# A change to a kernel

A Trainium2 kernel in Tile. Each change is traced through the code before it is run; then its result is given, and at the end why.

## The inputs

From the reference program:

~~~python
D_MODEL = 1024
BATCH = 1
SEQ = 1024
DEPTH = 1
HEAD_DIM = 64
RET_HEADS = 8
ATTN_HEADS = 8
ATTN_KV_HEADS = 2
ATTN_GROUP = ATTN_HEADS // ATTN_KV_HEADS
RET_WIDTH = RET_HEADS * HEAD_DIM
ATTN_WIDTH = ATTN_HEADS * HEAD_DIM
KV_WIDTH = ATTN_KV_HEADS * HEAD_DIM
MIX_WIDTH = RET_WIDTH + ATTN_WIDTH
IN_PROJ_WIDTH = 4 * RET_WIDTH + ATTN_WIDTH + 2 * KV_WIDTH
CHUNK = 128
WINDOW = 128
BLOCK = 128
PLE_DIM = 256
FFN_HIDDEN = ((8 * D_MODEL + 767) // 768) * 256
ALPHA = (2.0 * DEPTH) ** 0.25
BETA = (8.0 * DEPTH) ** -0.25
LN_EPS = 1e-5
GN_EPS = 1e-5
NEG_INF = -1e30
kernel_name = "hybrid_retention_swa_deepnorm_encoder"
_drawn_inputs = setup_inputs
def setup_inputs(seed: int = 0) -> dict:
    key = jax.random.key(seed)
    ks = jax.random.split(key, 18)
    nrm = lambda k, shape, scale: jax.random.normal(k, shape, jnp.float32) * scale
    base_log2 = -5.0 - jnp.arange(RET_HEADS, dtype=jnp.float32)
    return {
        "x": nrm(ks[0], (BATCH, SEQ, D_MODEL), 1.0),
        "p": nrm(ks[1], (DEPTH, BATCH, SEQ, PLE_DIM), 1.0),
        "w_in": nrm(ks[2], (DEPTH, D_MODEL, IN_PROJ_WIDTH), D_MODEL ** -0.5),
        "ret_decay_fwd": base_log2[None] + nrm(ks[3], (DEPTH, RET_HEADS), 0.1),
        "ret_decay_bwd": base_log2[None] + nrm(ks[4], (DEPTH, RET_HEADS), 0.1),
        "ret_gn_gain": 1.0 + nrm(ks[5], (DEPTH, RET_WIDTH), 0.02),
        "attn_sink": nrm(ks[6], (DEPTH, ATTN_HEADS), 0.5),
        "w_out": nrm(ks[7], (DEPTH, MIX_WIDTH, D_MODEL), BETA * MIX_WIDTH ** -0.5),
        "ln1_gain": 1.0 + nrm(ks[8], (DEPTH, D_MODEL), 0.02),
        "ln1_bias": nrm(ks[9], (DEPTH, D_MODEL), 0.02),
        "w_ffn_gate": nrm(ks[10], (DEPTH, D_MODEL, FFN_HIDDEN), D_MODEL ** -0.5),
        "w_ffn_up": nrm(ks[11], (DEPTH, D_MODEL, FFN_HIDDEN), D_MODEL ** -0.5),
        "w_ffn_down": nrm(ks[12], (DEPTH, FFN_HIDDEN, D_MODEL), BETA * FFN_HIDDEN ** -0.5),
        "w_ple_proj": nrm(ks[13], (DEPTH, PLE_DIM, D_MODEL), BETA * PLE_DIM ** -0.5),
        "w_ple_gate": nrm(ks[14], (DEPTH, D_MODEL, D_MODEL), D_MODEL ** -0.5),
        "ln2_gain": 1.0 + nrm(ks[15], (DEPTH, D_MODEL), 0.02),
        "ln2_bias": nrm(ks[16], (DEPTH, D_MODEL), 0.02),
    }
def setup_inputs(seed=0):
    import zlib
    import numpy as np
    out = dict(_drawn_inputs(seed))
    spreads = {}
    factors = {'ret_gn_gain': 8.0,
     'attn_sink': 8.0,
     'ln1_gain': 2.96,
     'ln1_bias': 2.809,
     'ln2_gain': 2.864,
     'ln2_bias': 2.858}
    for name, (base, spread) in spreads.items():
        noise = np.random.default_rng([zlib.crc32(name.encode()), seed]).standard_normal(out[name].shape)
        drawn = base * np.exp(spread * noise) if base else spread * noise
        out[name] = __import__('jax').numpy.asarray(drawn.astype(out[name].dtype))
    for name, factor in factors.items():
        out[name] = (out[name] * factor).astype(out[name].dtype)
    return out
~~~

## The kernel

This version passes the check below. Lines that stand in the diff are not repeated here, as marked.

~~~python
import concourse.bass as bass
import concourse.tile as tile
from concourse import mybir
F32 = mybir.dt.float32
F32R = mybir.dt.float32r
AF = mybir.ActivationFunctionType
ALU = mybir.AluOpType
AX = mybir.AxisListType
PSUM = bass.MemoryType.PSUM
P = 128
S = 1024
D = 1024
KT = D // P
NT = S // P
HF = 512
NPAIR = 4
HID = 2816
NHID = HID // P
ALPHA = 2.0 ** 0.25
EPS = 1e-5
# ... lines 21 to 28 stand in the diff
    act, dve, pool, pe, sp = nc.scalar, nc.vector, nc.gpsimd, nc.tensor, nc.sync
    import contextlib
    es = contextlib.ExitStack()
    ent = es.enter_context
    cp = ent(tc.tile_pool(name="cp", bufs=1))
    big = ent(tc.tile_pool(name="big", bufs=8))
    wp = ent(tc.tile_pool(name="wp", bufs=4))
    ps = ent(tc.tile_pool(name="ps", bufs=2, space=PSUM))
    uid = [0]
    def nm(s):
        uid[0] += 1
        return f"{s}{uid[0]}"
    def bank(tag, shape=(P, HF)):
        return ps.tile(list(shape), F32, tag=tag, name=nm("b" + tag))
    tags = ["mm", "s", "t", "o"]
    rot = [0]
    def anybank(shape=(P, HF)):
        rot[0] += 1
        return bank(tags[rot[0] % 4], shape)
    def split(raw, hi, lo):
        act.activation(hi, raw, AF.Copy)
        dve.tensor_tensor(lo, raw, hi.bitcast(F32), ALU.subtract)
    def mm3(o, lh, ll, rh, rl, start, stop):
        pe.matmul(o, lh, rh, start=start, stop=False)
        pe.matmul(o, lh, rl, start=False, stop=False)
        pe.matmul(o, ll, rh, start=False, stop=stop)
    last = {}
    def cmm(key, *args, **kw):
        ins = pe.matmul(*args, **kw)
        if key in last:
            tc.add_manual_dep(ins.ins, last[key], mybir.DependencyInfo(
                mybir.DependencyClass.NoSync, mybir.DependencyReason.DATA), reason="accumulation order")
        last[key] = ins.ins.name
    def rawt(w):
        return wp.tile([P, w], F32, tag="raw", bufs=2, name=nm("raw"))
    def unit(src, pl=None, tag="w", cut=1):
        r = rawt(HF)
        sp.dma_start(r, src)
        t = (pl or wp).tile([P, 2, HF], F32R, tag=tag, bufs=4, name=nm("w"))
        split(r, t[:, 0, :], t[:, 1, :])
        return t
    def unit2(src, pl=None, tag="w"):
        r = rawt(2 * HF)
        sp.dma_start(r, src)
        ts = []
        for i in range(2):
            t = (pl or wp).tile([P, 2, HF], F32R, tag=tag, bufs=4, name=nm("w"))
            split(r[:, i * HF:(i + 1) * HF], t[:, 0, :], t[:, 1, :])
            ts.append(t)
        return ts
    def big8(tag="H"):
        return big.tile([P, 2, S], F32R, tag=tag, name=nm("H"))
    bp = es.enter_context(contextlib.ExitStack())
# ... lines 82 to 108 stand in the diff
    skb = cp.tile([P, 8], F32, name="skb")
    sp.dma_start(skb, sink.partition_broadcast(P))
    gn = cp.tile([P, 4], F32, name="gn")
    sp.dma_start(gn, gng)
    rr = cp.tile([P, 24], F32, name="rr")
    sp.dma_start(rr[:, 0:16], dec_b.partition_broadcast(P))
    for h in range(2):
# ... lines 116 to 122 stand in the diff
    dve.tensor_scalar(m_, d_, 0.0, None, ALU.is_equal)
    dve.tensor_tensor(d_, d_, m_, ALU.subtract)
    dve.tensor_tensor(rr, rr, m_, ALU.subtract)
    dve.reciprocal(m_, d_)
    dve.tensor_tensor(rr, rr, m_, ALU.mult)
    lg = cp.tile([P, 24], F32, name="lg")
    dve.scalar_tensor_tensor(lg, rr, -1.0, t_, ALU.mult, ALU.mult)
    kd = cp.tile([P, 2, 8], F32, name="kd")
    act.activation(kd[:, 0, :], lg[:, 0:8], AF.Exp, scale=cst[:, C_KF:C_KF + 1])
# ... lines 132 to 167 stand in the diff
            sl = slice(h * HF, (h + 1) * HF)
            b = bank("mm")
            for kt in range(KT):
                c = slice((kt % 4) * P, (kt % 4 + 1) * P)
                wk = w[kt // 4]
                mm3(b, wk[:, 0, c], wk[:, 1, c], xs[kt][:, 0, sl], xs[kt][:, 1, sl], kt == 0, kt == KT - 1)
            evac(b, h)
    av = bt([P, NT, P], "av")
    def ev_av(b, h):
        tmp = bt([P, HF], "ym", 2)
        dve.tensor_copy(tmp, b)
        tb = bank("t", (P, 4, P))
        for j in range(4):
            pe.transpose(tb[:, j, :], tmp[:, j * P:(j + 1) * P], ident)
        act.activation(av[:, 4 * h:4 * h + 4, :], tb, AF.Copy)
    rv = bt([P, NT, HF], "rv")
    def proj_rv():
        wr = []
        for kt in range(KT):
            r = rawt(HF)
            sp.dma_start(r, w_rv[kt])
            t = big.tile([P, 2, HF], F32R, tag="A", name=nm("A"))
            split(r, t[:, 0, :], t[:, 1, :])
            wr.append(t)
        for t in range(NT):
            b = bank("mm")
            c = slice(t * P, (t + 1) * P)
            for kt in range(KT):
                mm3(b, xs[kt][:, 0, c], xs[kt][:, 1, c], wr[kt][:, 0, :], wr[kt][:, 1, :], kt == 0, kt == KT - 1)
            if t % 2:
                dve.tensor_copy(rv[:, t, :], b)
            else:
                act.activation(rv[:, t, :], b, AF.Copy)
    def retention_tables(i):
        qd = bt([P, 2, P], "qd")
        for d, c in ((0, C_QF), (1, C_QB)):
            act.activation(qd[:, d, :], cst[:, c:c + P], AF.Exp, scale=lg[:, 16 + 4 * d + i:17 + 4 * d + i])
        dt = bt([P, 2, P], "dt")
        for h in range(2):
            e = bt([P, 2, P], "sc", 3)
            act.activation(e[:, 0, :], cst[:, C_DP:C_DP + P], AF.Exp, scale=lg[:, 2 * i + h:2 * i + h + 1])
            act.activation(e[:, 1, :], cst[:, C_DN:C_DN + P], AF.Exp, scale=lg[:, 8 + 2 * i + h:9 + 2 * i + h])
            pool.tensor_tensor(e, e, cst[:, C_MF:C_MF + 2 * P].rearrange("p (a b) -> p a b", a=2), ALU.mult)
            pool.tensor_tensor(dt[:, h, :], e[:, 0, :], e[:, 1, :], ALU.add)
        return qd, dt
# ... lines 213 to 219 stand in the diff
                n = 4 * hh + j
                pe.transpose(tb[:, j, :], rk[:, n * P:(n + 1) * P], ident)
            kdec = bt([P, 2, 4, P], "kdec")
            for d in range(2):
                dve.tensor_tensor(
                    kdec[:, d].rearrange("p n (h e) -> p n h e", h=2),
                    tb.rearrange("p n (h e) -> p n h e", h=2),
                    kd[:, d, 2 * i:2 * i + 2].unsqueeze(1).unsqueeze(3).to_broadcast([P, 4, 2, 64]),
                    ALU.mult)
            for d in range(2):
                b = bank("t", (P, 4, P))
                js = [j for j in range(4) if 4 * hh + j != (7, 0)[d]]
                for j in js:
# ... lines 233 to 244 stand in the diff
            for h in range(2):
                b = bank("s", (P, 4, P))
                for j in range(4):
                    c = slice((4 * hh + j) * P, (4 * hh + j + 1) * P)
                    pe.matmul(b[:, j, :], rk[64 * h:64 * h + 64, c], rq[64 * h:64 * h + 64, c], start=True, stop=True)
                dve.tensor_tensor(pt[:, h], b, dt[:, h, :].unsqueeze(1).to_broadcast([P, 4, P]), ALU.mult)
            qq = bt([P, 2, 4, P], "qq")
            for d in range(2):
                dve.tensor_tensor(qq[:, d], rq[:, sl].rearrange("p (n c) -> p n c", n=4),
                                  qd[:, d, :].unsqueeze(1).to_broadcast([P, 4, P]), ALU.mult)
# ... lines 255 to 261 stand in the diff
                              start=start, stop=stop)
                if len(cr) == 2:
                    cmm(("r", i, hh), o[:, j, :], *cr[0], start=True, stop=False)
                    inner(0, False, False)
                    inner(1, False, False)
                    cmm(("r", i, hh), o[:, j, :], *cr[1], start=False, stop=True)
                else:
                    for h in range(2):
                        e = slice(64 * h, 64 * h + 64)
                        cmm(("r", i, hh), o[:, j, e], cr[0][0], cr[0][1][:, e], start=True, stop=False)
                        inner(h, False, True)
            og = o.rearrange("p n (h e) -> p (n h) e", h=2)
            sm = bt([P, 3, 8], "sm", 2)
# ... lines 275 to 376 stand in the diff
            g = ct([P, D], "ln", 2)
# ... lines 378 to 414 stand in the diff
            tb = anybank((P, 4, P))
            for j in range(4):
                k = 4 * q + j
# ... lines 418 to 455 stand in the diff
        wu = unit2(w_gu[j, 1], cpool, "u")
        at = big8()
        for h in range(2):
            sl = slice(h * HF, (h + 1) * HF)
            bb = []
            for w in (wg, wu):
                b = anybank()
                for kt in range(KT):
                    c = slice((kt % 4) * P, (kt % 4 + 1) * P)
                    wk = w[kt // 4]
                    mm3(b, wk[:, 0, c], wk[:, 1, c], hT[h][:, 0, kt, :], hT[h][:, 1, kt, :], kt == 0, kt == KT - 1)
                bb.append(b)
            sg = ct([P, HF], "sg", 2)
            act.activation(sg, bb[0], AF.Silu)
            dve.tensor_tensor(sg, sg, bb[1], ALU.mult)
            split(sg, at[:, 0, sl], at[:, 1, sl])
        return at
    def down_w(j):
        r = rawt(D)
        sp.dma_start(r, w_dn[j])
        t = big8()
        split(r, t[:, 0, :], t[:, 1, :])
        return t
    def down(ats, wds, last):
        n = len(ats)
        for t in range(NT):
            c = slice(t * P, (t + 1) * P)
            for h in range(2):
                sl = slice(h * HF, (h + 1) * HF)
                b = anybank()
                for k in range(n):
# ... lines 487 to 502 stand in the diff
    import numpy as np
    c = np.zeros((P, C_W), np.float32)
    s = np.arange(P, dtype=np.float32)[:, None]
    k = np.arange(P, dtype=np.float32)[None, :]
    c[:, C_ID:C_ID + P] = np.eye(P)
    c[:, C_DP:C_DP + P] = np.maximum(k - s, 0)
    c[:, C_DN:C_DN + P] = np.maximum(s - k, 0)
    c[:, C_MF:C_MF + P] = k >= s
    c[:, C_MB:C_MB + P] = k <= s
    c[:, C_BD:C_BD + P] = (k // 64) == (s // 64)
    c[:, C_QF:C_QF + P] = k + 1
    c[:, C_QB:C_QB + P] = P - k
    d = np.abs(np.arange(NKT, dtype=np.float32)[None, :] - P - s)
    c[:, C_BASE:C_BASE + NKT] = np.where(d <= P, -d, np.float32(-1e33))
# ... lines 517 to 523 stand in the diff
    import concourse.bacc as bacc
    from concourse.bass_utils import run_bass_kernel_spmd
    a = {k: np.asarray(v) for k, v in inputs.items()}
    w = a["w_in"][0]
    RQ, RK, RV, RG, AQ, AK, AV = 0, 512, 1024, 1536, 2048, 2560, 2688
    def cols(c, n=P):
        return w[:, c:c + n]
    def aqt(i):
        return np.concatenate([cols(AQ + 64 * i, 64), cols(AQ + 64 * (4 + i), 64)], axis=1)
    def mt(m):
        return m.reshape(KT, P, P).transpose(1, 0, 2).reshape(P, KT * P)
    x = a["x"][0]
    wo = a["w_out"][0]
    rows = []
    for i in range(4):
        rows.append(wo[i * P:(i + 1) * P])
        rows.append(np.concatenate([wo[512 + 64 * i:576 + 64 * i], wo[768 + 64 * i:832 + 64 * i]], axis=0))
    mts = [mt(cols(AV))]
    for i in range(1, 4):
        mts += [mt(cols(RK + i * P)), mt(cols(RQ + i * P)), mt(aqt(i))]
    mts += [mt(cols(RG + i * P)) for i in range(4)]
    wg, wu = a["w_ffn_gate"][0], a["w_ffn_up"][0]
    df, db = a["ret_decay_fwd"][0], a["ret_decay_bwd"][0]
    sk = a["attn_sink"][0]
    arrays = {
        "xT": x.T.reshape(KT, P, S),
        "xn": x.reshape(NT, P, 2, HF).transpose(0, 2, 1, 3),
# ... lines 551 to 559 stand in the diff
        "consts": const_table(),
        "dec_b": np.concatenate([df, db]),
        "dec_c": np.stack([np.concatenate([df[h::2], db[h::2]]) for h in range(2)]),
        "sink": np.stack([sk[:4], sk[4:]], axis=1).reshape(8),
        "gng": a["ret_gn_gain"][0].reshape(4, P).T,
        "lnp": np.concatenate([a["ln1_gain"], a["ln1_bias"], a["ln2_gain"], a["ln2_bias"]], axis=0),
    }
    nc = bacc.Bacc("TRN2", target_bir_lowering=False, num_devices=1, dynamic_dma_scratch_size=1024)
    feed, args = {}, {}
    for k, v in arrays.items():
        v = np.ascontiguousarray(v)
        feed["in_" + k] = v
        args[k] = nc.dram_tensor("in_" + k, v.shape, mybir.dt.from_np(v.dtype), kind="ExternalInput").ap()
    args["out"] = nc.dram_tensor("out_y", (NT, P, D), F32, kind="ExternalOutput").ap()
    with tile.TileContext(nc) as tc:
        layer(tc, **args)
    r = run_bass_kernel_spmd(nc, [feed], core_ids=[0])
    return r.results[0]["out_y"].reshape(1, S, D)
~~~

## The check

Each version is built for the chip and then run in the instruction-level simulator with its race detector on. The run must end, and the outputs must be finite and agree with the reference within bounds. A version can fail by a data race, a semaphore race, a deadlock, NaN or inf, wrong values, a read of memory that it has not written, or a refusal by the build. The simulator fills memory that was never written with NaN and refuses most reads of bytes that still belong to an earlier tile. Tile gives a tile its slot at its first write; tiles of one tag take their slots in the order in which the code first writes them, while other ready work may be reordered; a deadlock over slots is found when the kernel is built.

## Change 1, to the kernel above

~~~diff
--- before.py
+++ after.py
@@ -21,8 +21,8 @@
 NKT = 3 * P
 C_ID, C_DP, C_DN, C_MF, C_MB, C_BD = 0, 128, 256, 384, 512, 640
 C_QF, C_QB, C_BASE = 768, 896, 1024
-C_KF, C_KB, C_MH, C_TWO = 1408, 1409, 1410, 1412
-C_W = 1440
+C_KF, C_KB, C_MH, C_TWO = 1408, 1409, 1410, 1411
+C_W = 1412
 def layer(tc, xT, xn, w_first, w_mt, w_rv, w_out, w_pg, w_pe, pT, w_gu, w_dn,
           consts, dec_b, dec_c, sink, gng, lnp, out):
     nc = tc.nc
@@ -82,27 +82,43 @@
     bpool = bp.enter_context(tc.tile_pool(name="bp", bufs=1))
     def bt(shape, tag, bufs=None, dt=F32):
         return bpool.tile(list(shape), dt, tag=tag, bufs=bufs, name=nm(tag))
+    xr4 = bt([P, 4, S], "rv")
+    xraw = [xr4[:, k, :] for k in range(4)] + [bt([P, S], t) for t in ("kdec", "pt", "qq", "av")]
     xs = []
-    st_tags = ["mm", "mm", "s", "s", "t", "t", "o", "o"]
-    st = [bank(t) for t in st_tags]
-    xr4 = bt([P, 4, S], "rv")
-    xraw = [xr4[:, k, :] for k in range(4)] + [bt([P, S], t) for t in ("kv0", "kv1", "pt", "qq")]
+    st = {}
+    for (m, h), t in zip([(m, h) for m in range(4) for h in range(2)], ["mm", "mm", "t", "t", "s", "s", "o", "o"]):
+        st[m, h] = bank(t)
     wf = []
     for kt in range(KT):
-        if kt % 2 == 0:
-            wf = unit2(w_first[kt // 2])
         r = xraw[kt]
-        sp.dma_start(r, xT[kt])
         xt = big8()
+        if kt == 0:
+            w0 = rawt(2 * HF)
+            sp.dma_start(w0[:, :HF], w_first[0][:, :HF])
+            for h in range(2):
+                sl = slice(h * HF, (h + 1) * HF)
+                sp.dma_start(r[:, sl], xT[kt][:, sl])
+            sp.dma_start(w0[:, HF:], w_first[0][:, HF:])
+            wf = []
+            for j in range(2):
+                wt_ = wp.tile([P, 2, HF], F32R, tag="w", bufs=4, name=nm("w"))
+                wr = w0[:, j * HF:(j + 1) * HF]
+                dve.tensor_copy(wt_[:, 0, :], wr)
+                dve.tensor_tensor(wt_[:, 1, :], wr, wt_[:, 0, :].bitcast(F32), ALU.subtract)
+                wf.append(wt_)
+        else:
+            if kt % 2 == 0:
+                wf = unit2(w_first[kt // 2])
+            sp.dma_start(r, xT[kt])
         w = wf[kt % 2]
         for h in range(2):
-            split(r[:, h * HF:(h + 1) * HF], xt[:, 0, h * HF:(h + 1) * HF], xt[:, 1, h * HF:(h + 1) * HF])
+            sl = slice(h * HF, (h + 1) * HF)
+            split(r[:, sl], xt[:, 0, sl], xt[:, 1, sl])
         xs.append(xt)
-        for h in range(2):
-            for m in range(4):
-                sl = slice(h * HF, (h + 1) * HF)
-                mm3(st[2 * m + h], w[:, 0, m * P:(m + 1) * P], w[:, 1, m * P:(m + 1) * P],
-                    xt[:, 0, sl], xt[:, 1, sl], kt == 0, kt == KT - 1)
+        for m, h in ([(m, h) for m in range(4) for h in range(2)] if kt else [(m, h) for h in range(2) for m in range(4)]):
+            sl = slice(h * HF, (h + 1) * HF)
+            mm3(st[m, h], w[:, 0, m * P:(m + 1) * P], w[:, 1, m * P:(m + 1) * P],
+                xt[:, 0, sl], xt[:, 1, sl], kt == 0, kt == KT - 1)
     cst = cp.tile([P, C_W], F32, name="cst")
     sp.dma_start(cst, consts)
     ident = cst[:, C_ID:C_ID + P]
@@ -116,7 +132,7 @@
         sp.dma_start(rr[64 * h:64 * h + 64, 16:24], dec_c[h].partition_broadcast(64))
     lt = cp.tile([P, 4, 24], F32, name="lt")
     t_, u_, d_, m_ = (lt[:, i, :] for i in range(4))
-    pool.tensor_tensor(t_, cst[:, C_TWO:C_TWO + 24], rr, ALU.pow)
+    pool.tensor_tensor(t_, cst[:, C_TWO:C_TWO + 1].to_broadcast([P, 24]), rr, ALU.pow)
     dve.tensor_scalar(u_, t_, -1.0, 1.0, ALU.mult, ALU.add)
     act.activation(rr, u_, AF.Ln)
     dve.tensor_scalar(d_, u_, 1.0, None, ALU.subtract)
@@ -132,36 +148,40 @@
     act.activation(kd[:, 1, :], lg[:, 8:16], AF.Exp, scale=cst[:, C_KB:C_KB + 1])
     cd = cp.tile([P, 8], F32, name="cd")
     act.activation(cd, lg[:, 16:24], AF.Exp, scale=float(P))
+    def slope(i, g):
+        return 2.0 ** -(i + 4 * g + 1)
     def ev_rk(b, rk, h):
         act.activation(rk[:, h * HF:(h + 1) * HF], b, AF.Copy, scale=0.125)
     def ev_rq(b, rq, h):
         dve.tensor_copy(rq[:, h * HF:(h + 1) * HF], b)
-    def ev_aq(b, qs, h):
+    def ev_aq(b, qs, h, i):
         sl = slice(h * HF, (h + 1) * HF)
         for g in range(2):
+            sc_ = 0.125 / slope(i, g)
             a = slice(64 * g, 64 * g + 64)
             z = slice(64 * (1 - g), 64 * (1 - g) + 64)
-            act.activation(qs[g][a, sl], b[a], AF.Copy, scale=0.125)
-            dve.scalar_tensor_tensor(qs[g][z, sl], b[a], 0.125, qs[g][a, sl].bitcast(F32), ALU.mult, ALU.subtract)
+            act.activation(qs[g][a, sl], b[a], AF.Copy, scale=sc_)
+            dve.scalar_tensor_tensor(qs[g][z, sl], b[a], sc_, qs[g][a, sl].bitcast(F32), ALU.mult, ALU.subtract)
+    def new_pair():
+        return (bt([P, S], "rkq", 3), bt([P, S], "rkq", 3),
+                [bt([P, S], "aq", 3, F32R) for _ in range(2)])
+    pairs = [new_pair()]
     k1 = [bt([P, S], f"k1{g}", dt=F32R) for g in range(2)]
     klo = bt([P, S], "klo", dt=F32R)
     for h in range(2):
+        ev_rk(st[0, h], pairs[0][0], h)
+        ev_rq(st[1, h], pairs[0][1], h)
+    for h in range(2):
         sl = slice(h * HF, (h + 1) * HF)
-        b = st[h]
+        b = st[2, h]
         for g in range(2):
             a = slice(64 * g, 64 * g + 64)
             z = slice(64 * (1 - g), 64 * (1 - g) + 64)
             act.activation(k1[g][a, sl], b[a], AF.Copy)
             dve.tensor_tensor(klo[a, sl], b[a], k1[g][a, sl].bitcast(F32), ALU.subtract)
             act.activation(k1[g][z, sl], b[a], AF.Copy)
-    def new_pair():
-        return (bt([P, S], "rkq", 3), bt([P, S], "rkq", 3),
-                [bt([P, S], "aq", 3, F32R) for _ in range(2)])
-    pairs = [new_pair()]
     for h in range(2):
-        ev_rk(st[2 + h], pairs[0][0], h)
-        ev_rq(st[4 + h], pairs[0][1], h)
-        ev_aq(st[6 + h], pairs[0][2], h)
+        ev_aq(st[3, h], pairs[0][2], h, 0)
     def mtile(idx, evac):
         w = unit2(w_mt[idx])
         for h in range(2):
@@ -213,7 +233,7 @@
     def retention(i, y):
         rk, rq, _ = pairs[i]
         qd, dt = retention_tables(i)
-        A = [bt([P, NT, P], f"kv{d}") for d in range(2)]
+        A = [bt([P, NT - 1, P], f"kv{d}") for d in range(2)]
         for hh in range(2):
             tb = bank("t", (P, 4, P))
             for j in range(4):
@@ -233,12 +253,13 @@
                     n = 4 * hh + j
                     pe.matmul(b[:, j, :], kdec[:, d, j, :], rv[:, n, i * P:(i + 1) * P], start=True, stop=True)
                 j0, j1 = js[0], js[-1] + 1
-                dve.tensor_tensor(A[d][:, 4 * hh + j0:4 * hh + j1, :], b[:, j0:j1, :],
+                dve.tensor_tensor(A[d][:, 4 * hh + j0 - d:4 * hh + j1 - d, :], b[:, j0:j1, :],
                                   cst[:, C_BD:C_BD + P].unsqueeze(1).to_broadcast([P, j1 - j0, P]), ALU.mult)
         for n in range(1, 7):
             dve.scalar_tensor_tensor(A[0][:, n, :], A[0][:, n - 1, :], cd[:, i:i + 1], A[0][:, n, :], ALU.mult, ALU.add)
-            k = 7 - n
+            k = 6 - n
             dve.scalar_tensor_tensor(A[1][:, k, :], A[1][:, k + 1, :], cd[:, 4 + i:5 + i], A[1][:, k, :], ALU.mult, ALU.add)
+        yms = []
         for hh in range(2):
             sl = slice(hh * HF, (hh + 1) * HF)
             pt = bt([P, 2, 4, P], "pt")
@@ -255,7 +276,7 @@
             o = bank("o", (P, 4, P))
             for j in range(4):
                 n = 4 * hh + j
-                cr = [(qq[:, d, j, :], A[d][:, (n - 1, n + 1)[d], :]) for d in range(2) if n != (0, 7)[d]]
+                cr = [(qq[:, d, j, :], A[d][:, (n - 1, n)[d], :]) for d in range(2) if n != (0, 7)[d]]
                 def inner(h, start, stop):
                     e = slice(64 * h, 64 * h + 64)
                     cmm(("r", i, hh), o[:, j, e], pt[:, h, j, :], rv[:, n, i * P + 64 * h:i * P + 64 * h + 64],
@@ -275,102 +296,136 @@
             dve.tensor_reduce(sm[:, 0, :], og, AX.X, ALU.add, negate=True)
             ym = bt([P, 8, 64], "ym", 2)
             dve.scalar_tensor_tensor(ym, sm[:, 0, :].unsqueeze(2).to_broadcast([P, 8, 64]), 1.0 / 64, og, ALU.mult, ALU.add)
-            sq = bt([P, 8, 64], "sq")
+            sq = bt([P, 8, 64], "sq", 2)
             act.activation(sq, ym, AF.Square)
             dve.tensor_reduce(sm[:, 1, :], sq, AX.X, ALU.add)
             dve.tensor_scalar(sm[:, 1, :], sm[:, 1, :], 1.0 / 64, EPS, ALU.mult, ALU.add)
             pool.tensor_tensor(sm[:, 2, :], sm[:, 1, :], cst[:, C_MH:C_MH + 1].to_broadcast([P, 8]), ALU.pow)
             dve.tensor_tensor(ym, ym, sm[:, 2, :].unsqueeze(2).to_broadcast([P, 8, 64]), ALU.mult)
-            ymf = ym.rearrange("p (n h) e -> p n (h e)", h=2)
+            yms.append(ym.rearrange("p (n h) e -> p n (h e)", h=2))
+        def tail():
+            for hh in range(2):
+                tb = bank("t", (P, 4, P))
+                for j in range(4):
+                    pe.transpose(tb[:, j, :], yms[hh][:, j, :], ident)
+                act.activation(y[:, hh * HF:(hh + 1) * HF].rearrange("p (n c) -> p n c", n=4), tb, AF.Copy,
+                               scale=gn[:, i:i + 1])
+        return tail
+    def attention(i, y):
+        qs = pairs[i][2]
+        sts, os = {}, {}
+        def block(n):
+            hh, j = divmod(n, 4)
+            if j == 0:
+                sts[hh] = bt([P, 4, 4, 2], "st", 2)
+            st_ = sts[hh]
+            lo, hi = max(n - 1, 0), min(n + 2, NT)
+            nk = (hi - lo) * P
+            tc0 = C_BASE + (lo - n + 1) * P
+            qc = slice(n * P, (n + 1) * P)
+            sc = [bt([P, NKT + 4], "sc", 3) for _ in range(2)]
+            for g in range(2):
+                pool.tensor_copy(sc[g][:, nk:nk + 1], skb[:, 2 * i + g:2 * i + g + 1])
+            for g in range(2):
+                a = slice(64 * g, 64 * g + 64)
+                b = bank("s")
+                pe.matmul(b[:, :nk], qs[g][:, qc], k1[g][:, lo * P:hi * P], start=True, stop=False)
+                pe.matmul(b[:, :nk], qs[g][a, qc], klo[a, lo * P:hi * P], start=False, stop=True)
+                dve.tensor_tensor_reduce(sc[g][:, :nk], cst[:, tc0:tc0 + nk], b[:, :nk], slope(i, g),
+                                         skb[:, 2 * i + g:2 * i + g + 1], ALU.add, ALU.max, st_[:, 0, j, g:g + 1])
+            dve.tensor_scalar(st_[:, 1, j, :], st_[:, 0, j, :], -1.0, None, ALU.mult)
+            for g in range(2):
+                act.activation(sc[g][:, :nk + 1], sc[g][:, :nk + 1], AF.Exp, bias=st_[:, 1, j, g:g + 1],
+                               accum_out=st_[:, 2, j, g:g + 1])
+            pts = []
+            for g in range(2):
+                tb = bank("t", (P, 4, P))
+                for kb in range(hi - lo):
+                    pe.transpose(tb[:, kb, :], sc[g][:, kb * P:(kb + 1) * P], ident)
+                p_ = bt([P, 3, P], "ptr", 4)
+                act.activation(p_[:, :hi - lo, :], tb[:, :hi - lo, :], AF.Copy)
+                pts.append(p_)
+            return lo, hi, pts
+        def pv(n, lo, hi, pts):
+            hh, j = divmod(n, 4)
+            if j == 0:
+                os[hh] = bank("o", (P, 4, P))
+            for kb in range(hi - lo):
+                for g in range(2):
+                    cmm(("a", i, hh), os[hh][64 * g:64 * g + 64, j, :], av[:, lo + kb, 64 * g:64 * g + 64],
+                        pts[g][:, kb, :], start=kb == 0, stop=kb == hi - lo - 1)
+        def finish(hh):
+            yv = y[:, hh * HF:(hh + 1) * HF].rearrange("p (n c) -> p n c", n=4)
+            act.activation(yv, os[hh], AF.Copy)
+            st_ = sts[hh]
+            dve.reciprocal(st_[:, 3], st_[:, 2])
+            rb = bt([P, 4, 2, 64], "sq", 2)
+            pool.tensor_copy(rb, st_[:, 3].unsqueeze(3).to_broadcast([P, 4, 2, 64]))
             tb = bank("t", (P, 4, P))
             for j in range(4):
-                pe.transpose(tb[:, j, :], ymf[:, j, :], ident)
-            act.activation(y[:, sl].rearrange("p (n c) -> p n c", n=4), tb, AF.Copy, scale=gn[:, i:i + 1])
-    def attention(i, y):
-        qs = pairs[i][2]
-        al = bt([P, 2, NKT], "al")
-        for g in range(2):
-            pool.tensor_scalar(al[:, g, :], cst[:, C_BASE:C_BASE + NKT], 2.0 ** -(i + 4 * g + 1), None, ALU.mult)
-        for hh in range(2):
-            o = bank("o", (P, 4, P))
-            for j in range(4):
-                n = 4 * hh + j
-                lo, hi = max(n - 1, 0), min(n + 2, NT)
-                nk = (hi - lo) * P
-                tc0 = (lo - n + 1) * P
-                qc = slice(n * P, (n + 1) * P)
-                sc = [bt([P, NKT + 4], "sc", 3) for _ in range(2)]
-                st_ = bt([P, 4, 2], "st", 3)
-                for g in range(2):
-                    pool.tensor_copy(sc[g][:, nk:nk + 1], skb[:, 2 * i + g:2 * i + g + 1])
-                    a = slice(64 * g, 64 * g + 64)
-                    b = bank("s")
-                    pe.matmul(b[:, :nk], qs[g][:, qc], k1[g][:, lo * P:hi * P], start=True, stop=False)
-                    pe.matmul(b[:, :nk], qs[g][a, qc], klo[a, lo * P:hi * P], start=False, stop=True)
-                    dve.tensor_tensor_reduce(sc[g][:, :nk], al[:, g, tc0:tc0 + nk], b[:, :nk], 1.0,
-                                             skb[:, 2 * i + g:2 * i + g + 1], ALU.add, ALU.max, st_[:, 0, g:g + 1])
-                dve.tensor_scalar(st_[:, 1, :], st_[:, 0, :], -1.0, None, ALU.mult)
-                for g in range(2):
-                    act.activation(sc[g][:, :nk + 1], sc[g][:, :nk + 1], AF.Exp, bias=st_[:, 1, g:g + 1],
-                                   accum_out=st_[:, 2, g:g + 1])
-                dve.reciprocal(st_[:, 3, :], st_[:, 2, :])
-                pT_ = [bt([P, 3, P], "ptr", 3) for _ in range(2)]
-                for g in range(2):
-                    dve.tensor_scalar(sc[g][:, :nk], sc[g][:, :nk], st_[:, 3, g:g + 1], None, ALU.mult)
-                    tb = bank("t", (P, 4, P))
-                    for kb in range(hi - lo):
-                        pe.transpose(tb[:, kb, :], sc[g][:, kb * P:(kb + 1) * P], ident)
-                    if g:
-                        dve.tensor_copy(pT_[g][:, :hi - lo, :], tb[:, :hi - lo, :])
-                    else:
-                        act.activation(pT_[g][:, :hi - lo, :], tb[:, :hi - lo, :], AF.Copy)
-                for kb in range(hi - lo):
-                    for g in range(2):
-                        cmm(("a", i, hh), o[64 * g:64 * g + 64, j, :], av[:, lo + kb, 64 * g:64 * g + 64], pT_[g][:, kb, :],
-                                  start=kb == 0, stop=kb == hi - lo - 1)
-            act.activation(y[:, hh * HF:(hh + 1) * HF].rearrange("p (n c) -> p n c", n=4), o, AF.Copy)
-    proj_rv()
-    mtile(0, ev_av)
-    ys = []
-    for i in range(NPAIR):
-        yr = big.tile([P, S], F32, tag="A", name=nm("yr"))
-        ya = big.tile([P, S], F32, tag="A", name=nm("ya"))
-        ys += [yr, ya]
-        retention(i, yr)
-        attention(i, ya)
-        if i < 3:
-            pairs.append(new_pair())
-            pr = pairs[-1]
-            mtile(1 + 3 * i, lambda b, h: ev_rk(b, pr[0], h))
-            mtile(2 + 3 * i, lambda b, h: ev_rq(b, pr[1], h))
-            mtile(3 + 3 * i, lambda b, h: ev_aq(b, pr[2], h))
+                pe.transpose(tb[:, j, :], rb[:, j].rearrange("p g e -> p (g e)"), ident)
+            dve.tensor_tensor(yv, yv, tb, ALU.mult)
+        held = None
+        for n in range(NT):
+            got = block(n)
+            if held is not None:
+                pv(n - 1, *held)
+                if n == 5:
+                    finish(0)
+            held = got
+        def tail():
+            pv(NT - 1, *held)
+            finish(1)
+        return tail
+    ys = [None] * 8
+    def ytile(k):
+        ys[k] = big.tile([P, S], F32, tag="A", name=nm("y"))
+        return ys[k]
+    def project(i):
+        pr = new_pair()
+        pairs.append(pr)
+        mtile(3 * i - 2, lambda b, h: ev_rk(b, pr[0], h))
+        mtile(3 * i - 1, lambda b, h: ev_rq(b, pr[1], h))
+        mtile(3 * i, lambda b, h: ev_aq(b, pr[2], h, i))
     def ev_rg(i):
         def f(b, h):
-            s = bt([P, HF], "sq")
+            s = bt([P, HF], "sq", 2)
             sl = slice(h * HF, (h + 1) * HF)
             act.activation(s, b, AF.Silu)
             dve.tensor_tensor(ys[2 * i][:, sl], ys[2 * i][:, sl], s, ALU.mult)
         return f
-    for i in range(NPAIR):
+    def gate(i):
         mtile(10 + i, ev_rg(i))
+    mtile(0, ev_av)
+    ta = attention(0, ytile(1))
+    proj_rv()
+    ta()
+    tr = retention(0, ytile(0))
+    project(1)
+    tr()
+    for i in range(1, NPAIR):
+        ta = attention(i, ytile(2 * i + 1))
+        tr = retention(i, ytile(2 * i))
+        if i < 3:
+            project(i + 1)
+            ta()
+            tr()
+            gate(i - 1)
+        else:
+            gate(2)
+            ta()
+            tr()
+            gate(3)
     bp.close()
     cpool = ent(tc.tile_pool(name="cpool", bufs=1, reuse_waits="tile"))
     def ct(shape, tag, bufs=None, dt=F32):
         return cpool.tile(list(shape), dt, tag=tag, bufs=bufs, name=nm(tag))
+    order = [0, 1, 2, 3, 4, 5, 7, 6]
     yT = []
-    for y in ys:
+    for k in order:
         t = big8()
-        split(y, t[:, 0, :], t[:, 1, :])
+        split(ys[k], t[:, 0, :], t[:, 1, :])
         yT.append(t)
-    accs = []
-    bs = [bank(t) for t in st_tags]
-    for kt in range(KT):
-        w = unit(w_out[0, kt])
-        for t in range(NT):
-            c = slice(t * P, (t + 1) * P)
-            mm3(bs[t], yT[kt][:, 0, c], yT[kt][:, 1, c], w[:, 0, :], w[:, 1, :], kt == 0, kt == KT - 1)
-    w1 = [unit(w_out[1, kt], *((cpool, "u") if kt < 4 else (wp, "w"))) for kt in range(KT)]
-    lnw = []
     def load_ln(k):
         r = []
         for j in range(2):
@@ -378,37 +433,26 @@
             sp.dma_start(g, lnp[2 * k + j].partition_broadcast(P))
             r.append(g)
         return r
-    ln1 = load_ln(0)
+    accs, stts = [], []
     def zpart(t, h, b):
-        xr = rawt(HF)
+        xr = ct([P, HF], "sg", 2)
         sp.dma_start(xr, xn[t, h])
         dve.scalar_tensor_tensor(accs[t][:, h * HF:(h + 1) * HF], xr, ALPHA, b, ALU.mult, ALU.add)
-    def ln_stats(t, stt, h):
-        dve.bn_stats(stt[:, 6 * h:6 * h + 6], accs[t][:, h * HF:(h + 1) * HF])
-    def ln_apply(t, stt, g, b):
-        mv = stt[:, 12:14]
-        dve.bn_aggr(mv, stt[:, 0:12])
-        dve.tensor_scalar(stt[:, 14:15], mv[:, 1:2], EPS, None, ALU.add)
+        ln_stats(t, h)
+    def ln_stats(t, h):
+        dve.bn_stats(stts[t][:, 6 * h:6 * h + 6], accs[t][:, h * HF:(h + 1) * HF])
+    def ln_rstd(t):
+        stt = stts[t]
+        dve.bn_aggr(stt[:, 12:14], stt[:, 0:12])
+        dve.tensor_scalar(stt[:, 14:15], stt[:, 13:14], EPS, None, ALU.add)
         pool.tensor_tensor(stt[:, 15:16], stt[:, 14:15], cst[:, C_MH:C_MH + 1], ALU.pow)
-        dve.scalar_tensor_tensor(accs[t], accs[t], mv[:, 0:1], g, ALU.subtract, ALU.mult)
-        dve.scalar_tensor_tensor(accs[t], accs[t], stt[:, 15:16], b, ALU.mult, ALU.add)
-    stts = []
-    for t in range(NT):
-        accs.append(big.tile([P, D], F32, tag="A", name=nm("acc")))
-        stts.append(ct([P, 16], "stt", 8))
-        zpart(t, 0, bs[t])
-        ln_stats(t, stts[t], 0)
-    hT = [[None] * KT for _ in range(2)]
-    for t in range(NT):
-        c = slice(t * P, (t + 1) * P)
-        b = anybank()
-        for kt in range(KT):
-            mm3(b, yT[kt][:, 0, c], yT[kt][:, 1, c], w1[kt][:, 0, :], w1[kt][:, 1, :], kt == 0, kt == KT - 1)
-        zpart(t, 1, b)
-        ln_stats(t, stts[t], 1)
-        ln_apply(t, stts[t], *ln1)
-        if t % 4 == 0:
-            hT[t // 4] = ct([P, 2, KT, HF], f"h{t // 4}", dt=F32R)
+    def ln1_apply(t):
+        stt = stts[t]
+        ln_rstd(t)
+        dve.scalar_tensor_tensor(accs[t], accs[t], stt[:, 12:13], ln1[0], ALU.subtract, ALU.mult)
+        dve.scalar_tensor_tensor(accs[t], accs[t], stt[:, 15:16], ln1[1], ALU.mult, ALU.add)
+    hT = [None, None]
+    def to_hT(t):
         hh = hT[t // 4]
         tt = slice((t % 4) * P, (t % 4 + 1) * P)
         for q in range(2):
@@ -418,38 +462,78 @@
                 pe.transpose(tb[:, j, :], accs[t][:, k * P:(k + 1) * P], ident)
             act.activation(hh[:, 0, 4 * q:4 * q + 4, tt], tb, AF.Copy)
             dve.tensor_tensor(hh[:, 1, 4 * q:4 * q + 4, tt], tb, hh[:, 0, 4 * q:4 * q + 4, tt].bitcast(F32), ALU.subtract)
-    wpe = []
-    for k in range(2):
-        wpe += unit2(w_pe[k], cpool, "u")
-    wpg = []
+        act.activation(accs[t], accs[t], AF.Copy, scale=ALPHA)
+    wo = []
+    for kt in range(4):
+        wo.append(unit2(w_out[kt], *((wp, "w") if kt < 2 else (cpool, "u"))))
+    wbig = ct([P, 4, 2, 2, HF], "h1", dt=F32R)
+    for kt in range(4):
+        r = rawt(2 * HF)
+        sp.dma_start(r, w_out[4 + kt])
+        for j in range(2):
+            split(r[:, j * HF:(j + 1) * HF], wbig[:, kt, j, 0, :], wbig[:, kt, j, 1, :])
+        wo.append([wbig[:, kt, j] for j in range(2)])
+    def outp(b, t, h, kt):
+        c = slice(t * P, (t + 1) * P)
+        w = wo[kt][h]
+        mm3(b, yT[kt][:, 0, c], yT[kt][:, 1, c], w[:, 0, :], w[:, 1, :], kt == 0, kt == KT - 1)
+    def new_acc():
+        accs.append(big.tile([P, D], F32, tag="A", name=nm("acc")))
+        stts.append(ct([P, 16], "stt", 8))
+    bs = {(t, h): bank(tags[t]) for t in range(4) for h in range(2)}
     for kt in range(KT):
-        r = rawt(D)
-        sp.dma_start(r, w_pg[kt])
-        t = big8()
-        split(r, t[:, 0, :], t[:, 1, :])
-        wpg.append(t)
-    for t in range(NT):
-        r = rawt(2 * P)
-        sp.dma_start(r, pT[t])
-        pt = ct([P, 2, 2 * P], "p", 1, F32R)
-        split(r, pt[:, 0, :], pt[:, 1, :])
-        hh = hT[t // 4]
-        tt = slice((t % 4) * P, (t % 4 + 1) * P)
+        for t in range(4):
+            for h in range(2):
+                outp(bs[t, h], t, h, kt)
+    ln1 = load_ln(0)
+    for t in range(4):
+        new_acc()
         for h in range(2):
-            sl = slice(h * HF, (h + 1) * HF)
-            b = anybank()
-            for kt in range(KT):
-                mm3(b, hh[:, 0, kt, tt], hh[:, 1, kt, tt], wpg[kt][:, 0, sl], wpg[kt][:, 1, sl], kt == 0, kt == KT - 1)
+            zpart(t, h, bs[t, h])
+    hT[0] = ct([P, 2, KT, HF], "h0", dt=F32R)
+    for t in range(4):
+        ln1_apply(t)
+        to_hT(t)
+    for t in range(4, NT):
+        new_acc()
+        bb = [bank(tags[t % 2]) for _ in range(2)]
+        for kt in range(KT):
+            for h in range(2):
+                outp(bb[h], t, h, kt)
+        for h in range(2):
+            zpart(t, h, bb[h])
+        ln1_apply(t)
+    hT[1] = ct([P, 2, KT, HF], "h1", dt=F32R)
+    for t in range(4, NT):
+        to_hT(t)
+    def ple(h):
+        sl = slice(h * HF, (h + 1) * HF)
+        wpg = []
+        for k in range(4):
+            wpg += unit2(w_pg[h, k], *((wp, "w") if k % 2 == 0 else (cpool, "u")))
+        wpe = big8()
+        r = rawt(2 * HF)
+        sp.dma_start(r, w_pe[h])
+        split(r, wpe[:, 0, :], wpe[:, 1, :])
+        for t in range(NT):
+            r = ct([P, 2 * P], "pr", 2)
+            sp.dma_start(r, pT[t])
+            pt = ct([P, 2, 2 * P], "p", 1, F32R)
+            split(r, pt[:, 0, :], pt[:, 1, :])
+            hh = hT[t // 4]
+            tt = slice((t % 4) * P, (t % 4 + 1) * P)
             b2 = anybank()
             for k in range(2):
                 c = slice(k * P, (k + 1) * P)
-                we = wpe[2 * k + h]
-                mm3(b2, pt[:, 0, c], pt[:, 1, c], we[:, 0, :], we[:, 1, :], k == 0, k == 1)
+                mm3(b2, pt[:, 0, c], pt[:, 1, c], wpe[:, 0, k * HF:(k + 1) * HF], wpe[:, 1, k * HF:(k + 1) * HF], k == 0, k == 1)
+            b = anybank()
+            for kt in range(KT):
+                w = wpg[kt]
+                mm3(b, hh[:, 0, kt, tt], hh[:, 1, kt, tt], w[:, 0, :], w[:, 1, :], kt == 0, kt == KT - 1)
             sg = ct([P, HF], "sg", 2)
             act.activation(sg, b, AF.Sigmoid)
             dve.tensor_tensor(sg, sg, b2, ALU.mult)
-            dve.scalar_tensor_tensor(accs[t][:, sl], accs[t][:, sl], ALPHA, sg, ALU.mult, ALU.add)
-    ln2 = load_ln(1)
+            dve.tensor_tensor(accs[t][:, sl], accs[t][:, sl], sg, ALU.add)
     groups = [list(range(2 * g, 2 * g + 2)) for g in range(9)] + [list(range(18, 22))]
     def gate_up(j):
         wg = unit2(w_gu[j, 0])
@@ -487,16 +571,31 @@
                     mm3(b, ats[k][:, 0, c], ats[k][:, 1, c], wds[k][:, 0, sl], wds[k][:, 1, sl], k == 0, k == n - 1)
                 dve.tensor_tensor(accs[t][:, sl], accs[t][:, sl], b, ALU.add)
                 if last:
-                    ln_stats(t, stts[t], h)
+                    ln_stats(t, h)
             if last:
-                ln_apply(t, stts[t], *ln2)
-                sp.dma_start(out[t], accs[t])
+                ln_rstd(t)
+                stt = stts[t]
+                dve.scalar_tensor_tensor(stt[:, 14:15], stt[:, 12:13], -1.0, stt[:, 15:16], ALU.mult, ALU.mult)
+                for h in range(2):
+                    a = accs[t][:, h * HF:(h + 1) * HF]
+                    act.activation(a, a, AF.Identity, bias=stt[:, 14:15], scale=stt[:, 15:16])
+                    dve.tensor_tensor(a, a, ln2[0][:, h * HF:(h + 1) * HF], ALU.mult)
+                    (dve if t == NT - 1 else pool).tensor_tensor(a, a, ln2[1][:, h * HF:(h + 1) * HF], ALU.add)
+                    if t == NT - 1:
+                        sp.dma_start(out[t][:, h * HF:(h + 1) * HF], a)
+                if t < NT - 1:
+                    sp.dma_start(out[t], accs[t])
     prev = None
     for g, grp in enumerate(groups):
         ats = [gate_up(j) for j in grp]
         if prev is not None:
             down(*prev, False)
         prev = (ats, [down_w(j) for j in grp])
+        if g == 0:
+            ple(0)
+        elif g == 1:
+            ple(1)
+            ln2 = load_ln(1)
     down(*prev, True)
     es.close()
 def const_table():
@@ -517,7 +616,7 @@
     c[:, C_KF] = P - 1 - s[:, 0]
     c[:, C_KB] = s[:, 0]
     c[:, C_MH] = -0.5
-    c[:, C_TWO:C_TWO + 24] = 2.0
+    c[:, C_TWO] = 2.0
     return c
 def kernel(**inputs):
     import numpy as np
@@ -551,9 +650,9 @@
         "w_first": np.concatenate([cols(AK), cols(RK), cols(RQ), aqt(0)], axis=1).reshape(4, 2, P, HF).transpose(0, 2, 1, 3).reshape(4, P, 2 * HF),
         "w_mt": np.stack(mts),
         "w_rv": cols(RV, 512).reshape(KT, P, HF),
-        "w_out": np.stack(rows).reshape(KT, P, 2, HF).transpose(2, 0, 1, 3),
-        "w_pg": a["w_ple_gate"][0].reshape(KT, P, D),
-        "w_pe": a["w_ple_proj"][0].reshape(2, P, D),
+        "w_out": np.stack([rows[k] for k in (0, 1, 2, 3, 4, 5, 7, 6)]),
+        "w_pg": a["w_ple_gate"][0].reshape(4, 2, P, 2, HF).transpose(3, 0, 2, 1, 4).reshape(2, 4, P, 2 * HF),
+        "w_pe": a["w_ple_proj"][0].reshape(2, P, 2, HF).transpose(2, 1, 0, 3).reshape(2, P, 2 * HF),
         "pT": a["p"][0, 0].reshape(NT, P, 2, P).transpose(0, 3, 2, 1).reshape(NT, P, 2 * P),
         "w_gu": np.stack([np.stack([mt(wg[:, j * P:(j + 1) * P]), mt(wu[:, j * P:(j + 1) * P])]) for j in range(NHID)]),
         "w_dn": a["w_ffn_down"][0].reshape(NHID, P, D),
~~~

### Trace

1. Hunks in order.
- Constants: `C_TWO` 1412→1411, `C_W` 1440→1412.
- First projection: `xraw` tags change; `st` becomes a dict keyed `(m, h)`; the kt=0 weights are split on DVE.
- The `pow` base is broadcast from one column.
- `slope` is folded into `ev_aq`; the evacuations of `st` are re-indexed; `new_pair` moves up.
- `A` shrinks to `NT - 1` blocks and `A[1]` shifts by one; retention's tail is deferred (`yms`, tag "ym").
- Attention becomes `block`/`pv`/`finish`, touching tags "st", "sc", "ptr", "sq" and banks "s", "t", "o"; there is a new call order and `ytile` (tag "A").
- Out-projection: `order`, `wo`, `wbig` (tag "h1"), `bs`, `zpart` on "sg"; the ALPHA scaling moves to `to_hT`.
- `ple(h)` is placed inside the FFN loop; final LN is rewritten.
- Host: layouts of `w_out`, `w_pg`, `w_pe` change; the `w_first` line is context and unchanged.

2. Constants. `C_BASE + NKT` = 1024+384 = 1408 = `C_KF`. `C_TWO` = 1411 < `C_W` = 1412, and `c[:, C_TWO] = 2.0` writes it. The new read `cst[:, tc0:tc0 + nk]` with `tc0 = C_BASE + (lo - n + 1) * P`: n=0 gives 1152..1408, n=3 gives 1024..1408, n=7 gives 1024..1280. All lie inside the table.

3. What does column block m of the first projection hold? The host line is `np.concatenate([cols(AK), cols(RK), cols(RQ), aqt(0)], axis=1)`, so m=0 AK, m=1 RK, m=2 RQ, m=3 AQ. The reshape `(4, 2, P, HF).transpose(0, 2, 1, 3)` only pairs kt tiles; column order stays. The matmul writes `st[m, h]` from `w[:, 0, m * P:(m + 1) * P]`.
- Old: `st[2*m+h]`; k1 from `st[h]` (m=0), rk from `st[2 + h]` (m=1), rq from `st[4 + h]` (m=2), aq from `st[6 + h]` (m=3). This matches the host.
- New: `ev_rk(st[0, h], ...)` takes AK, `ev_rq(st[1, h], ...)` takes RK, `b = st[2, h]` feeds `k1`/`klo` with RQ, `ev_aq(st[3, h], ...)` takes AQ.
The new reads need the order RK, RQ, AK, AQ. Does anything permute the columns? `unit2` and the kt=0 split copy `w0[:, j * HF:(j + 1) * HF]` straight. So `k1`/`klo`, used by all four attention pairs, hold RQ heads 0–1, and retention pair 0 uses AK as keys and RK as queries. Every bank is fully written, the data has the same scale, and the values are finite but wrong on every schedule.

4. Retention indices. d=0 skips n=7 and writes `A[0]` 0..3, then 4..6. d=1 skips n=0: hh=0 has j0=1, j1=4 and writes 0..2; hh=1 writes 3..6. The scan runs k=5..0 and reads k+1 ≤ 6. `cr` reads `A[1][:, n]` for n=0..6, which is the old n+1. All seven blocks are written before they are read.

5. Attention arithmetic. `tensor_tensor_reduce(..., cst, b, slope, skb, add, max)`: with q scaled by 0.125/slope, (−d + b)·slope is the ALiBi score. If the scale sat elsewhere in that instruction the Trainium skill does not say; step 3 already makes the values wrong. Masked entries are −1e33·slope, finite, and the max is seeded with the sink, so Exp ≤ 1 and the sum ≥ 1, which keeps `reciprocal` finite. In `finish`, `rb[:, j]` is [q, (g e)], and its transpose [(g e), q] matches `os`. `st_[:, 2]` is written for j=0..3 before `finish(0)` at n=5.

6. Slots in the B phase.
- "xraw": the tags "kdec", "pt", "qq", "av" each hold a 4 KiB raw tile freed by its split, before `av`/`kdec` are first written.
- "o" (2): attention's `os[0]` is freed by `finish(0)`. `os[1]` is first written at `pv(4)`, n=5, and held until `ta`. In i≥1, retention's o(hh0) takes the free slot; o(hh1) waits on o(hh0), whose readers are the reduce and `ym`, neither behind `ta`.
- "ym" (2): both `yms` are held until `tr`. `ev_av`'s use precedes them; the next retention waits on `tr`, which needs only "t".
- "ptr" (4): the held pair plus the new pair. The last pair is released by `ta`.
- "aq" (3), "rkq" (3): `project(i+1)` needs pair i's scores finished, and these do not depend on `project`.
- "sq" (2): every user is short-lived.
- "A" (8): `ys[1]` is written by `finish(0)` before `proj_rv`, which asks for eight `wr` tiles live together, since every `t` reads all kt. `ys[1]` lives until the out-projection split. That makes 1+8 = 9 tiles in `bufs=8`.

7. Can the ninth request be avoided by reordering? In code, `ta = attention(0, ytile(1))` runs `finish(0)` at n=5, whose `act.activation(yv, os[hh], AF.Copy)` first writes `ys[1]`. `proj_rv()` follows. Tiles of one tag are first written in code order, so `ys[1]` takes a slot, then `wr[0..6]` take seven. `wr[7]` waits for a release.
- `wr[0..6]` are released after the t=7 matmuls. The t=0 group holds one "mm" bank and needs `wr[7]` at kt=7; t=1 holds the other and needs it too. t=2..7 get no "mm" bank, so no `wr` is freed.
- `ys[1]` is released by `split(ys[k], ...)` into `big8()`, tag "H", whose eight slots hold `xs`. It also needs `finish(1)`. `xs` are freed only after `proj_rv` and the gates, and `proj_rv` needs `wr[7]`.
The old order ran `proj_rv()` before any `yr`/`ya`, so eight slots sufficed. `big` is declared `bufs=8` and neither "A" call passes `bufs`. The cycle is closed: wr[7] → release of ys[1] → "H" slot → xs freed → proj_rv matmuls → wr[7].

8. Later phases, briefly. `order` matches the host `rows` order (…5, 7, 6), and `w_out[kt]` is [P, 1024] for `unit2`. `wbig` is 4·2·2·512·4 = 32 KiB, equal to `hT[1]` on "h1", which is written only after the last `outp`. `ple(0)` at g=0 holds "H" tiles ats 2 + wds 2 + `wpe` 1, within 8. `w_pg[h, k]` gives kt = 2k, 2k+1 in order, and `w_pe[h]` is indexed by k·HF. ALPHA is applied once in `to_hT`, after the transposes. The final LN bias is −mean·rstd. `ln2` is assigned at g=1 before `down(..., True)`. Dropping `al` and shrinking `A` offsets the "sq"/"ptr" growth; the full space total is not formed here.

9. Weighing. Two certain faults: the slot cycle on tag "A" (step 7), found when the kernel is built, and the column mismatch (step 3), visible only in outputs. The build comes first, so the forecast is a deadlock over "A" slots. Wrong values come second, and a refusal for space is a lesser possibility.

Verdict before the run: it deadlocks (chance of passing: 2 in 100).

### Result

The version deadlocked.

~~~text
DeadlockException: Deadlock detected!
Tile qd273_1643 (needed by I-1644, InstActivation from kernel.py::224) is waiting for a slot of tag 'qd' of pool 'bp' (bufs=1); all of that tag's slots are held by qd150_1021.
Tile qq175_1143 (needed by I-1144, InstTensorTensor from kernel.py::274) is waiting for a slot of tag 'qq' of pool 'bp' (bufs=1); all of that tag's slots are held by qq167_1100.
Tile sc212_1403 (needed by I-1405, InstTensorCopy from kernel.py::328) is waiting for a slot of tag 'sc' of pool 'bp' (bufs=3); all of that tag's slots are held by sc203_1377, sc204_1378, sc211_1402.
Tile A138_795 (needed by I-796, InstActivation from kernel.py::49) is waiting for a slot of tag 'A' of pool 'big' (bufs=8); all of that tag's slots are held by A124_760, A126_765, A128_770, A130_775, A132_780, A134_785, A136_790, y52_491.
Tile bmm141_850 (needed by I-851, InstMatmult from kernel.py::52) is waiting for a slot of tag 'mm' of pool 'ps' (bufs=2); all of that tag's slots are held by bmm139_798, bmm140_824.
Tile pt172_1130 (needed by I-1136, InstTensorTensor from kernel.py::271) is waiting for a slot of tag 'pt' of pool 'bp' (bufs=1); all of that tag's slots are held by pt164_1087.
Tile raw307_1799 (needed by I-1800, InstDMACopy from kernel.py::72) is waiting for a slot of tag 'raw' of pool 'wp' (bufs=2); all of that tag's slots are held by raw137_793, raw194_1297.
Tile w195_1299 (needed by I-1300, InstActivation from kernel.py::49) is waiting for a slot of tag 'w' of pool 'wp' (bufs=4); all of that tag's slots are held by w185_1179, w186_1182, w190_1239, w191_1242.
If the tiles on a line above must be live at the same time, raise bufs= for their tag or give some of them another tag.
  line 673, in kernel: with tile.TileContext(nc) as tc:
~~~

## Trying a fix

Steps 6 and 7: A138_795 is the eighth `wr`; tag A (bufs=8) is held by A124_760 to A136_790 and y52_491, with bmm139_798 and bmm140_824 waiting on it. `proj_rv()` must precede attention's y writes. Step 3's column order needs mending in `w_first` too.

~~~diff
--- before.py
+++ after.py
@@ -398,6 +398,6 @@
         mtile(10 + i, ev_rg(i))
     mtile(0, ev_av)
+    proj_rv()
     ta = attention(0, ytile(1))
-    proj_rv()
     ta()
     tr = retention(0, ytile(0))
@@ -648,5 +648,5 @@
         "xT": x.T.reshape(KT, P, S),
         "xn": x.reshape(NT, P, 2, HF).transpose(0, 2, 1, 3),
-        "w_first": np.concatenate([cols(AK), cols(RK), cols(RQ), aqt(0)], axis=1).reshape(4, 2, P, HF).transpose(0, 2, 1, 3).reshape(4, P, 2 * HF),
+        "w_first": np.concatenate([cols(RK), cols(RQ), cols(AK), aqt(0)], axis=1).reshape(4, 2, P, HF).transpose(0, 2, 1, 3).reshape(4, P, 2 * HF),
         "w_mt": np.stack(mts),
         "w_rv": cols(RV, 512).reshape(KT, P, HF),
~~~

All eight `wr` tiles now get slots before any y tile, so the "mm" groups can finish and release them; the eight y tiles then fit. No tile is added, so the space total stays, whereas a ninth A slot would cost 4 KiB. The host columns now match `st[0]` to `st[3]`. The remaining risk is a fault in the deferred tails or the late phases that the deadlock hid; their holds count out within their slots, so a pass is likely. Chance of passing: 83 in 100.

The patched version passed the check.

The run confirms that the order of calls was the fault; nothing was run on a chip. The patch cures it but gives up placing attention 0's y writes ahead of `proj_rv()`. The cause's "must precede" is too strong: as the build's message says, "give some of them another tag" is another way to break the cycle, for example for the `wr` tiles. The `w_first` hunk changes host data alone and cannot affect slots, so the moved call is what removed the deadlock. That the column hunk is needed for right values rests on step 3.

## Why change 1 failed

A tile keeps its slot until its last access, and tiles of one tag get their slots in the code order of their first writes; the first rule is borne out by the holders in the message, the second is stated with the check. Before the change, `proj_rv()` ran before any `yr` or `ya` was written, so its eight tiles had the whole tag.

The second fault has its own rule: the host's column block m has to be the projection that the readers of `st[m, h]` expect, and either side may be changed to make them agree. Before the change, `st[h]` fed `k1` and `st[2 + h]` fed `ev_rk`, which matched the host line.

On a chip. The build stops while the instructions are being ordered, so no program exists and nothing reaches a chip.

The trace in hindsight. The forecast was right. Steps 6 and 7 decided it.

One clause of step 6 is false: `tr` "needs only "t"". Its activation is also the first write of `ys[2 * i]`, so it needs an "A" slot as well; this does not change the finding.

Step 3's column mismatch was never run by itself, but the patched version reorders `w_first` as step 3 required. Step 5 left open where `slope` acts in `tensor_tensor_reduce`; the patched version keeps that line and its values agree, so the reading in step 5 is borne out. Step 8 left the space total unformed; the patched version adds no tile and was built, so it fits.

To carry over. When a change moves a call ahead of a block that needs many or all slots of a tag live together, check whether the moved call first writes a long-lived tile of that tag, and count it against `bufs`. Follow each holder to its last reader to see whether that reader depends on the waiting tile.
